# A change to a kernel

A Trainium2 kernel in Tile. Each change is traced through the code before it is run; then its result is given, and at the end why.

## The inputs

From the reference program:

~~~python
D_MODEL = 1024
BATCH = 1
SEQ = 1024
DEPTH = 1
NSA_HEADS = 8
NSA_KV_GROUPS = 2
NSA_HEAD_DIM = 64
CMP_LEN = 32
CMP_STRIDE = 16
CMP_HIDDEN = 128
SLC_LEN = 64
N_SELECT = 16
WINDOW = 512
Q_BLOCK = 128
FORCE_SCORE = 1e4
HGRN_HEADS = 4
HGRN_KEY_DIM = 128
HGRN_VAL_DIM = 128
HGRN_CHUNK = 64
D_FF = -(-8 * D_MODEL // (3 * 256)) * 256
RMS_EPS = 1e-6
NSA_WIDTH = NSA_HEADS * NSA_HEAD_DIM
NSA_KV_WIDTH = NSA_KV_GROUPS * NSA_HEAD_DIM
HGRN_KEY_WIDTH = HGRN_HEADS * HGRN_KEY_DIM
HGRN_VAL_WIDTH = HGRN_HEADS * HGRN_VAL_DIM
MIX_WIDTH = NSA_WIDTH + HGRN_VAL_WIDTH
IN_SIZES = (NSA_WIDTH,) + (NSA_KV_WIDTH,) * 6 + (3 * NSA_HEADS, HGRN_KEY_WIDTH, HGRN_KEY_WIDTH, HGRN_VAL_WIDTH, HGRN_VAL_WIDTH)
IN_WIDTH = sum(IN_SIZES)
kernel_name = 'nsa_hgrn2_hybrid_layer'
_drawn_inputs = setup_inputs
def setup_inputs(seed: int = 0) -> dict:
    key = jax.random.key(seed)
    k = jax.random.split(key, 17)
    f32 = jnp.float32
    dh = NSA_HEAD_DIM
    def nrm(kk, shape, scale):
        return jax.random.normal(kk, shape, f32) * scale
    return {
        'x': nrm(k[0], (BATCH, SEQ, D_MODEL), 1.0),
        'norm_mix': 1.0 + nrm(k[1], (DEPTH, D_MODEL), 0.02),
        'w_in': nrm(k[2], (DEPTH, D_MODEL, IN_WIDTH), D_MODEL ** -0.5),
        'q_norm': 1.0 + nrm(k[3], (DEPTH, dh), 0.02),
        'k_norm': 1.0 + nrm(k[4], (DEPTH, 3, dh), 0.02),
        'cmp_pos_k': nrm(k[5], (DEPTH, CMP_LEN, dh), 0.5),
        'cmp_pos_v': nrm(k[6], (DEPTH, CMP_LEN, dh), 0.5),
        'cmp_k_w1': nrm(k[7], (DEPTH, CMP_LEN * dh, CMP_HIDDEN), (CMP_LEN * dh) ** -0.5),
        'cmp_k_w2': nrm(k[8], (DEPTH, CMP_HIDDEN, dh), CMP_HIDDEN ** -0.5),
        'cmp_v_w1': nrm(k[9], (DEPTH, CMP_LEN * dh, CMP_HIDDEN), (CMP_LEN * dh) ** -0.5),
        'cmp_v_w2': nrm(k[10], (DEPTH, CMP_HIDDEN, dh), CMP_HIDDEN ** -0.5),
        'hgrn_lb_logits': nrm(k[11], (DEPTH + 1, HGRN_KEY_WIDTH), 0.5),
        'hgrn_o_norm': 1.0 + nrm(k[12], (DEPTH, HGRN_VAL_DIM), 0.02),
        'w_out': nrm(k[13], (DEPTH, MIX_WIDTH, D_MODEL), MIX_WIDTH ** -0.5),
        'norm_ffn': 1.0 + nrm(k[14], (DEPTH, D_MODEL), 0.02),
        'w_gate_up': nrm(k[15], (DEPTH, D_MODEL, 2 * D_FF), D_MODEL ** -0.5),
        'w_down': nrm(k[16], (DEPTH, D_FF, D_MODEL), D_FF ** -0.5),
    }
def setup_inputs(seed=0):
    import zlib
    import numpy as np
    out = dict(_drawn_inputs(seed))
    spreads = {}
    factors = {'norm_mix': 4.07,
     'q_norm': 8.0,
     'k_norm': 8.0,
     'cmp_pos_k': 2.792,
     'hgrn_o_norm': 7.136,
     'norm_ffn': 13.1,
     'cmp_pos_v': 4.645}
    for name, (base, spread) in spreads.items():
        noise = np.random.default_rng([zlib.crc32(name.encode()), seed]).standard_normal(out[name].shape)
        drawn = base * np.exp(spread * noise) if base else spread * noise
        out[name] = jnp.asarray(drawn.astype(out[name].dtype))
    for name, factor in factors.items():
        out[name] = (out[name] * factor).astype(out[name].dtype)
    return out
~~~

## The kernel

This version passes the check below. Parts that the changes do not touch are left out, as marked.

~~~python
from contextlib import ExitStack
import concourse.bass as bass
import concourse.tile as tile
from concourse import mybir
from concourse._compat import with_exitstack
from concourse.masks import make_identity
F32 = mybir.dt.float32
F32R = mybir.dt.float32r
BF16 = mybir.dt.bfloat16
I32 = mybir.dt.int32
U8 = mybir.dt.uint8
AF = mybir.ActivationFunctionType
OP = mybir.AluOpType
AX = mybir.AxisListType
PSUM = bass.MemoryType.PSUM
P = 128
D = 1024
T = 1024
NT = T // P
NK = D // P
DH = 64
HEADS = 8
GROUPS = 2
NCMP = 63
D_FF = 2816
NF = D_FF // P
EPS = 1e-6
FILL = 6.5
PRE = 4
EXTRA = 1
LATE = 4
KEEP = 2
C_Q, C_KC, C_VC, C_KS, C_VS, C_KW, C_VW, C_G, C_HQ, C_HF, C_HI, C_HG = (
    0, 512, 640, 768, 896, 1024, 1152, 1280, 1304, 1816, 2328, 2840)
@with_exitstack
def hybrid_layer(ctx: ExitStack, tc: tile.TileContext, x, x_t, par, w_in, k_norm, pos_k, pos_v,
                 ck_w1, ck_w2, cv_w1, cv_w2, w_out, norm_ffn, w_gu, w_down, cst, hmask, out):
    nc = tc.nc
    V, A, G, PE = nc.vector, nc.scalar, nc.gpsimd, nc.tensor
    const = ctx.enter_context(tc.tile_pool(name="const", bufs=1))
    small = ctx.enter_context(tc.tile_pool(name="small", bufs=2))
    big = ctx.enter_context(tc.tile_pool(name="big", bufs=1))
    wring = ctx.enter_context(tc.tile_pool(name="wring", bufs=8))
    raw = ctx.enter_context(tc.tile_pool(name="raw", bufs=3))
    ps = ctx.enter_context(tc.tile_pool(name="ps", bufs=1, space=PSUM))
    acc_n = [0]
    def acc():
        acc_n[0] ^= 1
        return ps.tile([P, 512], F32, name=f"a{acc_n[0]}", tag=f"a{acc_n[0]}", bufs=1)
    def ps_s():
        return ps.tile([P, 1024], F32, name="ps_s", tag="S", bufs=2)
    six = [0, None]
    def bank6():
        six[0] = (six[0] + 1) % 6
        if six[0] < 2:
            return acc()
        if six[0] % 2 == 0:
            six[1] = ps_s()
        return six[1][:, 512 * (six[0] % 2):512 * (six[0] % 2) + 512]
    def ps_t():
        return ps.tile([P, 512], F32, name="ps_t", tag="T", bufs=2)
    def wpages():
        return (raw.tile([P, 1024], F32, name="wraw", tag="r"), wring.tile([P, 1024], F32R, name="whi", tag="w"),
                wring.tile([P, 1024], F32R, name="wlo", tag="w"))
    def rpage():
        return raw.tile([P, 1024], F32, name="rpage", tag="r")
    def split(hi, lo, src, gain=None):
        if gain is None:
            A.activation(hi, src, AF.Copy)
            V.tensor_tensor(lo, src, hi.bitcast(F32), op=OP.subtract)
        else:
            A.activation(hi, src, AF.Copy, scale=gain)
            V.scalar_tensor_tensor(lo, src, gain, hi.bitcast(F32), op0=OP.mult, op1=OP.subtract)
    def mm3(o, ah, al, bh, bl, first, last):
        PE.matmul(o, ah, bh, start=first, stop=False)
        PE.matmul(o, ah, bl, start=False, stop=False)
        PE.matmul(o, al, bh, start=False, stop=last)
    def rsqrt(y, ss, n, scale, eps, parts=P):
        v = small.tile([P, 64], F32, name="rs_v", tag="rs_v")[:parts, :n]
        t = small.tile([P, 64], F32, name="rs_t", tag="rs_t")[:parts, :n]
        V.tensor_scalar(v, ss, scale, eps, op0=OP.mult, op1=OP.add)
        V.tensor_scalar(t.bitcast(I32), v.bitcast(I32), 1, None, op0=OP.logical_shift_right)
        V.tensor_scalar(y.bitcast(I32), t.bitcast(I32), -1, 0x5F3759DF, op0=OP.mult, op1=OP.add)
        for _ in range(3):
            V.tensor_tensor(t, y, y, op=OP.mult)
            V.scalar_tensor_tensor(t, t, -0.5, v, op0=OP.mult, op1=OP.mult)
            V.scalar_tensor_tensor(y, t, 1.5, y, op0=OP.add, op1=OP.mult)
    ident = const.tile([P, P], F32, name="ident")
    make_identity(nc, ident)
    identb = const.tile([P, P], BF16, name="identb")
    V.tensor_copy(identb, ident)
    par_t = const.tile([P, 18], F32, name="par_t")
    gains = const.tile([P, 24], F32, name="gains")
    lb_a = const.tile([P, 4], F32, name="lb_a")
    lb_b = const.tile([P, 4], F32, name="lb_b")
    gmx = par_t[:, 10:18]
    og = gains[:, 0:1]
    gq = gains[:, 1:2]
    hT_h = big.tile([P, NK, T], F32R, name="hT_h", tag="A1")
    hT_l = big.tile([P, NK, T], F32R, name="hT_l", tag="A2")
    kv1 = big.tile([P, NK, T], F32, name="kv1", tag="KV")
    rs_b = kv1[:, 7, :]
    vtok = kv1[:, 0:4, :].rearrange("p a (b e) -> p (a b) e", b=2)
    p12 = ExitStack()
    gpool = p12.enter_context(tc.tile_pool(name="gpool", bufs=1))
    cmask = gpool.tile([P, 1024], BF16, name="cmask")
    kc_st = gpool.tile([P, 256], F32R, name="kc_st")
    vc_st = gpool.tile([P, GROUPS, P], F32R, name="vc_st")
    vc_up = gpool.tile([P, GROUPS, P], F32R, name="vc_up")
    valid = gpool.tile([P, 1], F32, name="valid")
    kgain = gpool.tile([P, 3, DH], F32, name="kgain")
    gates = gpool.tile([P, NT, 24], F32, name="gates")
    rs_q = gpool.tile([P, 64], F32, name="rs_q")
    rsx = gpool.tile([P, NT], F32, name="rsx")
    rsh = gpool.tile([P, NT], F32, name="rsh")
    mixers = ExitStack()
    gmix = gpool.tile([P, 4, T], F32, name="gmix")
    qtok = gpool.tile([P, NT, 512], F32, name="qtok")
    xpool = mixers.enter_context(tc.tile_pool(name="xpool", bufs=1))
    hm = xpool.tile([P, 7, 2, 64], U8, name="hm")
    swap = xpool.tile([P, P], F32, name="swap")
    G.memset(swap, 0.0)
    G.affine_select(swap, swap, pattern=[[1, P]], compare_op=OP.not_equal, fill=1.0, base=1 - P, channel_multiplier=1)
    w_in3 = w_in[0].rearrange("(c p) n -> p c n", p=P)
    def in_load(cols, ncols, c0, c1):
        pages = [w[:, :(c1 - c0) * ncols].rearrange("p (c n) -> p c n", n=ncols) for w in wpages()]
        o = 0
        for s, w in cols:
            nc.sync.dma_start(pages[0][:, :, o:o + w], w_in3[:, c0:c1, s:s + w])
            o += w
        return c0, c1, *pages
    def in_split(loaded, ncols):
        parts = {}
        for c0, c1, r, hi, lo in loaded:
            split(hi, lo, r)
            for c in range(c0, c1):
                parts[c] = (hi[:, c - c0, :], lo[:, c - c0, :])
        return parts
    def in_units(cols, ncols, cuts=(0, 4, 8)):
        parts = {}
        for c0, c1 in zip(cuts, cuts[1:]):
            parts.update(in_split([in_load(cols, ncols, c0, c1)], ncols))
        return parts
    def tok_group(parts, ncols, evac, order=range(NT), bank=acc):
        for t in order:
            a = bank()
            for c in range(NK):
                wh, wl = parts[c]
                mm3(a[:, :ncols], hT_h[:, c, t * P:(t + 1) * P], hT_l[:, c, t * P:(t + 1) * P], wh, wl,
                    c == 0, c == NK - 1)
            evac(t, a)
    def tok_group4(parts, ncols, evac, order, bank):
        banks = [bank() for _ in order]
        for c0 in (0, 4):
            for a, t in zip(banks, order):
                for c in range(c0, c0 + 4):
                    wh, wl = parts[c]
                    mm3(a[:, :ncols], hT_h[:, c, t * P:(t + 1) * P], hT_l[:, c, t * P:(t + 1) * P], wh, wl,
                        c == 0, c == NK - 1)
                if c0:
                    evac(t, a)
    def dim_tile(parts, j, evac):
        for hf in range(2):
            a = acc()
            sl = slice(hf * 512, (hf + 1) * 512)
            for c in range(NK):
                wh, wl = parts[c]
                mm3(a, wh[:, j * P:(j + 1) * P], wl[:, j * P:(j + 1) * P], hT_h[:, c, sl], hT_l[:, c, sl],
                    c == 0, c == NK - 1)
            evac(hf, a)
    def norm_stats(src, junk):
        ss = small.tile([P, 1], F32, name="n_ss", tag="n_ss")
        rs = small.tile([P, 1], F32, name="n_rs", tag="n_rs", bufs=NT)
        A.activation(junk, src, AF.Square, accum_out=ss)
        rsqrt(rs, ss, 1, 1.0 / D, EPS)
        return rs
    with tc.tile_pool(name="p0", bufs=1) as p0:
        ones = p0.tile([P, 1], F32, name="ones")
        V.memset(ones, 1.0)
        ssx = p0.tile([P, NT], F32, name="ssx")
        nc.sync.dma_start(par_t, par)
        def x_stats(t):
            xn = p0.tile([P, D], F32, name="xn", tag="xn", bufs=2)
            nc.sync.dma_start(xn, x[0, t * P:(t + 1) * P, :])
            A.activation(xn, xn, AF.Square, accum_out=ssx[:, t:t + 1])
        six[0], six[1] = 1, None
        banks = [ps_t(), acc(), acc(), ps_t()] + [bank6() for _ in range(4)]
        for c in range(NK):
            xt = p0.tile([P, T], F32, name="xt", tag="xt", bufs=3)
            if c % 2 == 0:
                r, hi, lo = (w.rearrange("p (two n) -> p two n", two=2) for w in wpages())
            cuts = (0, 512, T) if c == 0 else (0, T)
            for a, b in zip(cuts, cuts[1:]):
                nc.sync.dma_start(xt[:, a:b], x_t[c * P:(c + 1) * P, a:b])
                if a == 0 and c < 2:
                    nc.sync.dma_start(r[:, c], w_in3[:, c, C_HI:C_HI + 512])
                elif a == 0 and c % 2 == 0:
                    nc.sync.dma_start(r, w_in3[:, c:c + 2, C_HI:C_HI + 512])
                split(hT_h[:, c, a:b], hT_l[:, c, a:b], xt[:, a:b], gmx[:, c:c + 1])
                if a == 0:
                    split(hi[:, c % 2], lo[:, c % 2], r[:, c % 2])
            for t in range(NT):
                mm3(banks[t], hT_h[:, c, t * P:(t + 1) * P], hT_l[:, c, t * P:(t + 1) * P], hi[:, c % 2], lo[:, c % 2],
                    c == 0, c == NK - 1)
                if c == NK - 1:
                    A.activation(vtok[:, t, :], banks[t], AF.Copy)
        for t in range(NT):
            x_stats(t)
        rsqrt(rsx, ssx, NT, 1.0 / D, EPS)
        V.tensor_scalar(rsh, rsx, 0.5, None, op0=OP.mult)
        for k in range(2):
            pt = ps_t()
            for t in range(4):
                PE.transpose(pt[:, t * P:(t + 1) * P], rsx[:, 4 * k + t:4 * k + t + 1].broadcast_to([P, P]), ident)
            A.activation(rs_b[:, 512 * k:512 * (k + 1)], pt, AF.Copy)
        for t in range(NT):
            G.tensor_scalar(vtok[:, t, :], vtok[:, t, :], rsx[:, t:t + 1], ones, op0=OP.mult, op1=OP.mult)
        c0 = p0.tile([P, 1024], F32, name="c0", tag="xn", bufs=2)
        nc.sync.dma_start(c0, cst[:, 0:1024])
        V.tensor_copy(cmask, c0)
        nc.sync.dma_start(valid, cst[:, 1024:1025])
        c1 = p0.tile([P, 1024], F32, name="c1", tag="xn", bufs=2)
        nc.sync.dma_start(c1[:, :896], hmask)
        V.tensor_copy(hm.rearrange("p l e n -> p (l e n)"), c1[:, :896])
        nc.sync.dma_start(kgain, k_norm.broadcast_to([P, 3, DH]))
        V.tensor_scalar(og, par_t[:, 8:9], 0.5, None, op0=OP.mult)
        V.tensor_scalar(gq, par_t[:, 9:10], 0.125, None, op0=OP.mult)
        l0, l1, mx, e, den = par_t[:, 0:4], par_t[:, 4:8], gains[:, 4:8], gains[:, 8:16], gains[:, 16:20]
        V.tensor_tensor(mx, l0, l1, op=OP.max)
# ... lines 230 to 236 left out
        V.tensor_scalar(lb_b, lb_b, 0.5, 0.5, op0=OP.mult, op1=OP.add)
    def across(first, dims):
        return bass.AP(tensor=first.tensor, offset=first.offset, ap=[list(first.ap[0])] + dims)
    def hgrn_head(h, hp, fp, qp, kp):
# ... lines 241 to 245 left out
        a3 = At.rearrange("p (c t) -> p c t", c=NT)
        V.tensor_tensor(a3, sd.rearrange("p (c t) -> p c t", c=NT),
                        ident[:, None, :].broadcast_to([P, NT, P]), op=OP.mult)
        V.tensor_tensor(qp, qp, fp, op=OP.mult)
# ... lines 250 to 273 left out
        tot = small.tile([P, NT], F32, name="tot", tag="tot")
# ... lines 275 to 293 left out
        ss = small.tile([P, NT], F32, name="o_ss", tag="o_ss")
        rs = small.tile([P, NT], F32, name="o_rs", tag="o_rs")
# ... lines 296 to 298 left out
        V.tensor_tensor(rs, rs, rsx, op=OP.mult)
# ... lines 300 to 306 left out
    def queries(k, order=range(NT), parts=None):
        def ev(t, a):
            A.activation(qtok[:, t, k * 256:(k + 1) * 256], a[:, :256], AF.Copy, scale=rsx[:, t:t + 1])
        parts = parts or in_units([(C_Q + 256 * k, 256)], 256)
        tok_group(parts, 256, ev, order)
        return parts
    with tc.tile_pool(name="hg", bufs=2) as hp:
        def gate_pair(h):
            gparts = in_units([(C_HG + h * P, 256)], 256)
            def ev_g(t, a):
                o = gmix[:, h:h + 2, t * P:(t + 1) * P]
                a3 = a[:, 0:256].rearrange("p (h n) -> p h n", h=2)
                A.activation(o, a3, AF.Tanh, scale=rsh[:, t:t + 1])
                V.scalar_tensor_tensor(o, o, 1.0, a3, op0=OP.add, op1=OP.mult)
            tok_group(gparts, 256, ev_g)
        def head(h):
            fp = hp.tile([P, T], F32, name="fp")
            qp = hp.tile([P, T], F32, name="qp")
            kp = hp.tile([P, T], F32, name="kp")
            parts = in_units([(C_HQ + h * P, P), (C_HF + h * P, P)], 256)
            def ev_q(hf, a):
                sl = slice(hf * 512, (hf + 1) * 512)
                V.tensor_tensor(qp[:, sl], a, rs_b[:, sl], op=OP.mult)
                A.activation(kp[:, sl], qp[:, sl], AF.Tanh, scale=0.5)
                V.scalar_tensor_tensor(qp[:, sl], kp[:, sl], 1.0, qp[:, sl], op0=OP.add, op1=OP.mult)
            def ev_f(hf, a):
                sl = slice(hf * 512, (hf + 1) * 512)
                V.tensor_tensor(fp[:, sl], a, rs_b[:, sl], op=OP.mult)
                A.activation(fp[:, sl], fp[:, sl], AF.Tanh, scale=0.5)
                V.tensor_scalar(kp[:, sl], fp[:, sl], -1.0, 1.0, op0=OP.mult, op1=OP.add)
                V.tensor_scalar(kp[:, sl], kp[:, sl], lb_a[:, h:h + 1], None, op0=OP.mult)
                V.tensor_scalar(fp[:, sl], fp[:, sl], lb_a[:, h:h + 1], lb_b[:, h:h + 1], op0=OP.mult, op1=OP.add)
            dim_tile(parts, 0, ev_q)
            dim_tile(parts, 1, ev_f)
            hgrn_head(h, hp, fp, qp, kp)
        gate_pair(0)
        head(0)
        head(1)
        gate_pair(2)
        head(2)
        head(3)
        def ev_c(t, a):
            A.activation(kcv[t // 4].rearrange("p (t n) -> p t n", n=256)[:, t % 4], a[:, 0:256], AF.Copy,
                         scale=rsx[:, t:t + 1])
        kcv = kv1[:, 4, :], kv1[:, 7, :]
        tok_group(in_units([(C_KC, 256)], 256), 256, ev_c)
        queries(0)
    dram = ctx.enter_context(tc.tile_pool(name="dram", bufs=1, space=bass.MemoryType.DRAM))
    x1_d = dram.tile([T, D], F32, name="x1_d")
    act_d = dram.tile([D_FF, T], F32, name="act_d")
    hq = [(t, n) for t in range(NT) for n in range(2)]
    def out_half(k0):
        parts = []
        for c in range(k0, k0 + 4):
            r, hi, lo = wpages()
            nc.sync.dma_start(r, w_out[0, c * P:(c + 1) * P, :])
            split(hi, lo, r)
            parts.append((hi, lo))
        return parts
    def out_tile(parts, t, n, mh, ml, bank):
        sl = slice(n * 512, (n + 1) * 512)
        a = bank()
        for c in range(4):
            wh, wl = parts[c]
            mm3(a, mh[:, c * P:(c + 1) * P], ml[:, c * P:(c + 1) * P], wh[:, sl], wl[:, sl], c == 0, c == 3)
        V.tensor_tensor(x1[:, t, sl], a, x1[:, t, sl], op=OP.add)
    def mixhl():
        return rpage().bitcast(F32R).rearrange("p (two n) -> p two n", two=2)
    def bank_f():
        return ps.tile([P, 512], F32, name="a1", tag="a1", bufs=1)
    mixed = {}
    def mix_parts(src):
        m = mixhl()
        mh, ml = (m[:, i].rearrange("p (c n) -> p c n", c=4) for i in range(2))
        V.tensor_copy(mh, src)
        V.tensor_tensor(ml, src, mh.bitcast(F32), op=OP.subtract)
        return m[:, 0], m[:, 1]
    def hgrn_out(t, n, bank=bank_f):
        if n == 0 and t:
            mixed[t] = mix_parts(gmix[:, :, t * P:(t + 1) * P])
        out_tile(w_b, t, n, *mixed[t], bank)
    with tc.tile_pool(name="cp", bufs=1) as cp:
        kcn = cp.tile([P, GROUPS, P], F32R, name="kcn")
# ... lines 390 to 393 left out
        def comp_gather(which):
            w1, w2, pos = ((ck_w1, ck_w2, pos_k), (cv_w1, cv_w2, pos_v))[which]
            w1t = cp.tile([P, 16, P], F32, name="w1t", tag="w1t")
            nc.sync.dma_start(w1t, w1[0].rearrange("(l p) n -> p l n", p=P))
            w2t = cp.tile([P, DH], F32, name="w2t", tag="w2t", bufs=2)
            nc.sync.dma_start(w2t, w2[0])
            post = cp.tile([16, P], F32, name="post", tag="post")
            nc.sync.dma_start(post, pos[0].rearrange("(l two) d -> l (two d)", two=2))
            kk = cp.tile([P, 16, P], F32, name="kk", tag="kk")
# ... lines 403 to 405 left out
            def ev(hf, a):
                for g in range(GROUPS):
                    for odd in range(2):
                        src = a[g * DH:(g + 1) * DH, :].rearrange("p (n l two) -> p two l n", l=8, two=2)[:, odd]
                        k3 = kk[odd * DH:(odd + 1) * DH, :, g * NCMP:(g + 1) * NCMP]
                        n0, n1 = 32 * hf, min(32 * hf + 32, NCMP)
                        A.activation(k3[:, 0:8, n0:n1], src[:, :, 0:n1 - n0], AF.Copy)
                        m0 = max(n0 - 1, 0)
                        V.tensor_copy(k3[:, 8:16, m0:32 * hf + 31], src[:, :, m0 + 1 - n0:32])
# ... lines 415 to 427 left out
        def comp_gelu(ph):
            bias = cp.tile([P, 1], F32, name="bias", tag="bias", bufs=2)
            V.tensor_copy(bias, ph[:, 126:127])
            u = cp.tile([P, 128], F32, name="u", tag="u", bufs=2)[:, 0:126]
            w = cp.tile([P, 128], F32, name="w", tag="w", bufs=2)[:, 0:126]
# ... lines 433 to 440 left out
        def comp_out(which, w, w2t):
# ... lines 442 to 445 left out
            if which == 0:
                n = cp.tile([P, GROUPS, DH], F32, name="n", tag="post")
# ... lines 448 to 450 left out
                ss = cp.tile([P, 2], F32, name="ss", tag="ss")
                rs = cp.tile([P, 2], F32, name="rs", tag="rs")
# ... lines 453 to 462 left out
        def comp_keys():
            pk = ps_t()
            for g in range(GROUPS):
                PE.transpose(pk[:, g * P:(g + 1) * P], kcn[:, g, :].bitcast(F32), ident)
            V.tensor_copy(kc_st[:, 0:128].rearrange("p (g n) -> p g n", g=GROUPS),
                          pk[:, 0:256].rearrange("p (g n) -> p g n", g=GROUPS)[:, :, 0:64])
# ... lines 469 to 476 left out
        kv2 = big.tile([P, NK, T], F32R, name="kv2", tag="KV")
        kst = {(b, g): kv2[:, 2 * b + g, :] for b in range(2) for g in range(GROUPS)}
        vst = [kv2[:, 4 + 2 * b:6 + 2 * b, :].rearrange("p a (t g e) -> p (a t) g e", t=4, g=GROUPS) for b in range(2)]
        ssq = small.tile([P, 64], F32, name="ssq", tag="ssq", bufs=1)
        for t in range(NT):
            jq = cp.tile([P, 512], F32, name="jq", tag="kraw", bufs=2)
# ... lines 483 to 485 left out
        def keys_out(b, hf, kd):
            for g in range(GROUPS):
                pt = ps_t()
                for t in range(4):
                    PE.transpose(pt[:, t * P:(t + 1) * P], kd[:, t, g, :].bitcast(F32), ident)
                A.activation(kst[b, g][:, hf * 512:(hf + 1) * 512], pt, AF.Copy)
        turned = None
        for b in (1, 0):
            ncols = (256, 280)[b]
            parts = in_units([((C_KS, C_KW)[b], ncols)], ncols, ((0, 4, 8), (0, 3, 6, 8))[b])
            for hf in range(2):
                kraw = cp.tile([P, 4, GROUPS, DH], F32, name="kraw", tag="kraw", bufs=2)
                kd = cp.tile([P, 4, GROUPS, P], F32R, name="kd", tag=("w1t", "kk")[hf])
                def ev(t, a, b=b, kraw=kraw):
                    a3 = a[:, 0:256].rearrange("p (k g d) -> p k g d", k=2, g=GROUPS)
                    r1 = rsx[:, t:t + 1]
                    A.activation(kraw[:, t % 4], a3[:, 0], AF.Copy, scale=r1)
                    vh = vst[b][:, t, :, 0:DH]
                    A.activation(vh, a3[:, 1], AF.Copy, scale=r1)
                    V.scalar_tensor_tensor(vst[b][:, t, :, DH:P], a3[:, 1], r1, vh.bitcast(F32), op0=OP.mult,
                                           op1=OP.subtract)
                    if b == 1:
                        A.activation(gates[:, t, :], a[:, 256:280], AF.Tanh, scale=rsh[:, t:t + 1])
# ... lines 509 to 513 left out
                if b == 0 and hf == 1:
                    x1 = big.tile([P, NT, D], F32, name="x1", tag="A1")
# ... lines 516 to 525 left out
                ss = small.tile([P, 8], F32, name="k_ss", tag="k_ss")
                rs = small.tile([P, 8], F32, name="k_rs", tag="k_rs")
# ... lines 528 to 537 left out
        V.tensor_scalar(gates, gates, 0.5, 0.5, op0=OP.mult, op1=OP.add)
    mixers.close()
    pbig = big.tile([P, 8, 1024], F32, name="pbig", tag="A2")
    pflat = pbig.rearrange("p a n -> p (a n)")
    with tc.tile_pool(name="at", bufs=1) as at:
        g_bc = at.tile([P, D], F32, name="g_bc")
# ... lines 544 to 561 left out
        def bank_t():
            return bank4s() if free[0] else ps_t()
        turns = [0, None]
        def bank4s():
            turns[0] = (turns[0] + 1) % 4
            if turns[0] < 2:
                return ps_t()
            if turns[0] == 2:
                turns[1] = ps_s()
            return turns[1][:, 512 * (turns[0] - 2):512 * (turns[0] - 1)]
        def bank_o():
            return ps.tile([P, 512], F32, name="a0", tag="a0", bufs=1)
        def segs(n):
            return [(0, n)] if n <= 512 else [(0, n // 2), (n // 2, n // 2)]
        def prep(qb):
# ... lines 577 to 580 left out
            for g in range(GROUPS):
# ... lines 582 to 584 left out
                q = at.tile([P, 2, 4, P], F32R, name="q", tag="q", bufs=3)
# ... lines 586 to 600 left out
            nm = small.tile([P, HEADS], F32, name="c_nm", tag="c_nm")
            den = small.tile([P, HEADS], F32, name="c_den", tag="c_den")
# ... lines 603 to 617 left out
        def score(qb, g, b, qs):
# ... lines 619 to 622 left out
            for r in range(4):
# ... lines 624 to 642 left out
                nm = small.tile([P, 1], F32, name="nm", tag="nm", bufs=4)
                den = small.tile([P, 1], F32, name="den", tag="den", bufs=4)
# ... lines 645 to 652 left out
        def values(qb, g, b, kb0, wts, o):
            for kb in range(kb0, qb + 1):
                pt = bank_t()
                i = kb - kb0 if b == 0 or qb < 4 else 0 if kb == kb0 else 1 if kb == qb else kb - kb0 + 1
                c0 = i * P
                for r in range(4):
                    PE.transpose(pt[:, r * P:(r + 1) * P], wts[r][:, c0:c0 + P], ident)
                ph = at.tile([P, 2, 512], F32R, name="ph", tag="ph", bufs=2)
                A.activation(ph[:, 0], pt, AF.Copy)
                V.tensor_tensor(ph[:, 1], pt, ph[:, 0].bitcast(F32), op=OP.subtract)
                PE.matmul(o, vst[b][:, kb, g, :], ph[:, 0], start=b == 0 and kb == kb0, stop=False)
                PE.matmul(o, vst[b][:, kb, g, :], ph[:, 1], start=False, stop=False)
        def finish(qb, g, pc3, o):
# ... lines 666 to 669 left out
            ph = at.tile([P, 2, 512], F32R, name="ph", tag="ph", bufs=2)
# ... lines 671 to 679 left out
            f = at.tile([P, 2, P], F32, name="fold", tag="fold")
# ... lines 681 to 690 left out
        w_t, load = None, 0
# ... lines 692 to 722 left out
    opA = big.tile([P, 2, 2, 4, 512], F32R, name="opA", tag="A2")
    opB = big.tile([P, 2, 2, 4, 512], F32R, name="opB", tag="KV")
    ff = ctx.enter_context(tc.tile_pool(name="ff", bufs=1))
    opC = ff.tile([P, 3, 2, 4, 512], F32R, name="opC", tag="opC")
    b11, b21, b22, t1o, t2o, t3o, t4o = (opA[:, 0], opA[:, 1], opB[:, 0], opB[:, 1], opC[:, 0], opC[:, 1], opC[:, 2])
    bank_i = [0]
    def bank4():
        bank_i[0] = (bank_i[0] + 1) % 4
        if bank_i[0] < 2:
            return ps_t()
        return acc()
    def operand(op, src, t):
        pt = bank4()
        for c in range(4):
            PE.transpose(pt[:, c * P:(c + 1) * P], src[:, c * P:(c + 1) * P], ident)
        pv = pt.rearrange("p (c n) -> p c n", c=4)
        hs = op[:, 0, :, t * P:(t + 1) * P]
        A.activation(hs, pv, AF.Copy)
        V.tensor_tensor(op[:, 1, :, t * P:(t + 1) * P], pv, hs.bitcast(F32), op=OP.subtract)
    w_gu3 = w_gu[0].rearrange("(c p) n -> p c n", p=P)
    ring = [4, None]
    def bank8():
        i = ring[0]
        ring[0] = (i + 1) % 8
        if i < 2:
            return acc()
        if i < 4:
            return ps_t()
        if i % 2 == 0:
            ring[1] = ps_s()
        return ring[1][:, 512 * (i % 2):512 * (i % 2) + 512]
    def product(src, op):
        o = bank8()
        w = wring.tile([P, 2, 512], F32R, name="wop", tag="w")
        split(w[:, 0], w[:, 1], src)
        for c in range(4):
            sl = slice(c * P, (c + 1) * P)
            mm3(o, w[:, 0, sl], w[:, 1, sl], op[:, 0, c], op[:, 1, c], c == 0, c == 3)
        return o
    def epage():
        return ff.tile([P, 512], F32, name="epage", tag="e", bufs=2)
    def gate_up_a(f):
        a = {}
        for j in range(2):
            r = rpage() if f * j != 1 else None
            for k in range(2):
                a[k, j] = r[:, 512 * k:512 * (k + 1)] if r is not None else epage()
                nc.sync.dma_start(a[k, j].rearrange("p (c n) -> p c n", c=4),
                                  w_gu3[:, 4 * j:4 * j + 4, k * D_FF + f * P:k * D_FF + (f + 1) * P])
        return a, product(a[0, 0], b11), product(a[0, 1], b21)
    def gate_up_sum(f, o1, o2):
        p1, c11 = (tmp[:, 4 * (f % 2) + i] for i in range(2))
        A.activation(p1, o1, AF.Copy)
        V.tensor_tensor(c11, o2, p1, op=OP.add)
    def gate_up_s1(f, a):
        s1 = tmp[:, 8 + f % 2] if f else ff.tile([P, 512], F32, name="s1", tag="d", bufs=5)
        G.tensor_tensor(s1, a[1, 0], a[1, 1], op=OP.add)
        G.tensor_tensor(a[1, 0], a[0, 0], a[1, 0], op=OP.subtract)
        return s1
    dif = {}
    def pair_a(t):
        operand(b22, x1[:, t + 4, 512:1024], t)
        if t == 3:
            V.tensor_tensor(x1[:, 7, 0:512], x1[:, 7, 0:512], x1[:, 3, 0:512], op=OP.subtract)
        operand(t1o, x1[:, t + 4, 0:512], t)
    def pair_d(t):
        xa, xb = x1[:, t, :], x1[:, t + 4, :]
        d = dif[t] = [ff.tile([P, 512], F32, name=f"d{i}", tag="d", bufs=5) for i in range(3)]
        (G if t < 3 else V).tensor_tensor(d[0], xb[:, 512:1024], xb[:, 0:512], op=OP.subtract)
        G.tensor_tensor(d[1], d[0], xa[:, 0:512], op=OP.subtract)
        G.tensor_tensor(d[2], xa[:, 512:1024], d[0], op=OP.subtract)
    def pair_b(t):
        for i, op in enumerate((t2o, t3o, t4o)):
            operand(op, dif[t][i], t)
# ... lines 797 to 809 left out
    tmp = big.tile([P, 16, 512], F32, name="tmp", tag="A1")
    def gate_up_b(f, a, s1):
        u2, c11, u3, c22 = (tmp[:, 4 * (f % 2) + i] for i in range(4))
        q = product(s1, t1o)
        G.tensor_tensor(s1, s1, a[0, 0], op=OP.subtract)
        V.tensor_tensor(u2, product(s1, t2o), u2, op=OP.add)
        G.tensor_tensor(a[0, 1], a[0, 1], s1, op=OP.subtract)
        V.tensor_tensor(u3, product(a[1, 0], t3o), u2, op=OP.add)
        V.tensor_tensor(c22, q, u3, op=OP.add)
        V.tensor_tensor(u2, q, u2, op=OP.add)
        V.tensor_tensor(u3, product(a[1, 1], t4o), u3, op=OP.add)
        V.tensor_tensor(u2, product(a[0, 1], b22), u2, op=OP.add)
        for hf, (gt, up) in enumerate(((c11, u3), (u2, c22))):
            th = ff.tile([P, 512], F32, name="th", tag="d", bufs=5)
# ... lines 824 to 836 left out
    NH = NF // 2
    act_a = big.tile([P, 16, 512], F32, name="act_a", tag="A2")
    act_b = big.tile([P, 16, 512], F32, name="act_b", tag="KV")
    act_c = ff.tile([P, 24, 512], F32, name="act_c", tag="opC")
    pages = ([act_a[:, i] for i in range(16)] + [act_b[:, i] for i in range(16)] + [act_c[:, i] for i in range(24)])
    a11, a12, a21, a22, tw = (pages[NH * i:NH * (i + 1)] for i in range(5))
    res = big.tile([P, 16, 512], F32, name="res", tag="A1")
    p1, v5, u4, c11 = (res[:, 4 * i:4 * i + 4] for i in range(4))
    def act_load(first, n, f, hf):
        tl, o = (act_a, first) if first < 16 else (act_b, first - 16) if first < 32 else (act_c, first - 32)
        nc.sync.dma_start(tl[:, o:o + n], act_d[f * P:(f + n) * P, hf * 512:(hf + 1) * 512].rearrange(
            "(i p) n -> p i n", p=P))
    act_plan = [(0, 2, 0, 0), (2, 2, 2, 0), (4, 3, 4, 0), (7, 4, 7, 0),
                (11, 3, 11, 0), (14, 2, 14, 0), (16, 3, 16, 0), (19, 3, 19, 0),
                (22, 4, 0, 1), (33, 3, 11, 1), (26, 3, 4, 1), (36, 4, 14, 1), (29, 3, 7, 1), (32, 1, 10, 1),
                (40, 4, 18, 1)]
    def w_pair(i, kh, nh):
        n = min(2, NH - i)
        r = rpage().rearrange("p (two n) -> p two n", two=2)
        f = kh * NH + i
        nc.sync.dma_start(r[:, :n], w_down[0, f * P:(f + n) * P, nh * 512:(nh + 1) * 512].rearrange(
            "(i p) n -> p i n", p=P))
        return [r[:, j] for j in range(n)]
    def parts_of(src):
        w = wring.tile([P, 2, 512], F32R, name="wop", tag="w")
        split(w[:, 0], w[:, 1], src)
        return w[:, 0], w[:, 1]
    def x_page(tok, nh, t):
        e = ff.tile([P, 512], F32, name="x_page", tag="d", bufs=5)
        row = (4 * tok + t) * P
        nc.sync.dma_start(e, x1_d[row:row + P, nh * 512:(nh + 1) * 512])
        return e
    def put(tok, nh, t, src):
        row = (4 * tok + t) * P
        nc.sync.dma_start(out[0, row:row + P, nh * 512:(nh + 1) * 512], src)
    def product4(acts, weights, done):
        o = [bank8() for _ in range(4)]
        last = []
        for i in range(NH):
            (ah, al), (wh, wl) = parts_of(acts(i)), parts_of(weights(i))
            last.append((ah, al, wh, wl))
            if i < NH - 2:
                for t in range(4):
                    mm3(o[t], ah[:, t * P:(t + 1) * P], al[:, t * P:(t + 1) * P], wh, wl, i == 0, False)
        for t in ((0, 2, 1, 3)):
            for i in range(NH - 2, NH):
                ah, al, wh, wl = last[i]
                mm3(o[t], ah[:, t * P:(t + 1) * P], al[:, t * P:(t + 1) * P], wh, wl, False, i == NH - 1)
            done(t, o[t])
    def loaded(kh, nh):
        cur = []
        def get(i):
            if i % 2 == 0:
                cur[:] = w_pair(i, kh, nh)
            return cur[i % 2]
        return get
    def plan(n):
        for _ in range(n):
            if act_plan:
                act_load(*act_plan.pop(0))
    plan(4)
    b11w, b12w, b21w, b22w = loaded(0, 0), loaded(0, 1), loaded(1, 0), loaded(1, 1)
    def acts1(i):
        if i >= 3 and i % 2:
            plan(1)
        return a11[i]
    def done1(t, o):
        A.activation(p1[:, t], o, AF.Copy)
        G.tensor_tensor(c11[:, t], p1[:, t], x_page(0, 0, t), op=OP.add)
    product4(acts1, b11w, done1)
    def acts2(i):
        plan(1)
        return a12[i]
    def done2(t, o):
        V.tensor_tensor(c11[:, t], o, c11[:, t], op=OP.add)
        put(0, 0, t, c11[:, t])
    product4(acts2, b21w, done2)
    def acts5(i):
        V.tensor_tensor(a21[i], a21[i], a22[i], op=OP.add)
        return a21[i]
    def weights5(i):
        b12 = b12w(i)
        G.tensor_tensor(tw[i], b12, b11w(i), op=OP.subtract)
        return tw[i]
    def done5(t, o):
        A.activation(v5[:, t], o, AF.Copy)
    product4(acts5, weights5, done5)
    def acts6(i):
        V.tensor_tensor(a21[i], a21[i], a11[i], op=OP.subtract)
        return a21[i]
    def weights6(i):
        G.tensor_tensor(tw[i], b22w(i), tw[i], op=OP.subtract)
        return tw[i]
    def done6(t, o):
        V.tensor_tensor(p1[:, t], o, p1[:, t], op=OP.add)
        G.tensor_tensor(u4[:, t], p1[:, t], v5[:, t], op=OP.add)
        G.tensor_tensor(u4[:, t], u4[:, t], x_page(0, 1, t), op=OP.add)
    product4(acts6, weights6, done6)
    def acts7(i):
        V.tensor_tensor(a11[i], a22[i], a21[i], op=OP.subtract)
        return a11[i]
    def weights7(i):
        b11 = b11w(i)
        G.tensor_tensor(b11, tw[i], b11, op=OP.subtract)
        return b11
    def done7(t, o):
        V.tensor_tensor(p1[:, t], o, p1[:, t], op=OP.add)
        G.tensor_tensor(v5[:, t], v5[:, t], p1[:, t], op=OP.add)
        G.tensor_tensor(v5[:, t], v5[:, t], x_page(1, 1, t), op=OP.add)
        put(1, 1, t, v5[:, t])
        G.tensor_tensor(p1[:, t], p1[:, t], x_page(1, 0, t), op=OP.add)
    product4(acts7, weights7, done7)
    def acts3(i):
        G.tensor_tensor(a12[i], a12[i], a21[i], op=OP.subtract)
        return a12[i]
    def done3(t, o):
        V.tensor_tensor(u4[:, t], o, u4[:, t], op=OP.add)
        put(0, 1, t, u4[:, t])
    product4(acts3, b22w, done3)
    def weights4(i):
        b21 = b21w(i)
        G.tensor_tensor(b21, tw[i], b21, op=OP.subtract)
        return b21
    def done4(t, o):
        V.tensor_tensor(p1[:, t], p1[:, t], o, op=OP.subtract)
        put(1, 0, t, p1[:, t])
    product4(lambda i: a22[i], weights4, done4)
def _order():
    import numpy as np
    o = np.arange(T).reshape(NT, P)
    o[1::2] = o[1::2, ::-1].copy()
    return o.reshape(T)
def _arrays(inputs):
    import numpy as np
    a = {n: np.asarray(v) for n, v in inputs.items()}
    x = a['x'][:, _order()]
    x_t = x[0].T
    par = np.concatenate([a['hgrn_lb_logits'].reshape(8, P).T, a['hgrn_o_norm'].reshape(1, P).T,
                          np.concatenate([a['q_norm'], a['q_norm']], axis=1).T, a['norm_mix'].reshape(NK, P).T], axis=1)
    cst, hm = _constants()
    rest = ['w_in', 'k_norm', 'cmp_pos_k', 'cmp_pos_v', 'cmp_k_w1', 'cmp_k_w2', 'cmp_v_w1', 'cmp_v_w2', 'w_out',
            'norm_ffn', 'w_gate_up', 'w_down']
    return [(n, np.ascontiguousarray(v)) for n, v in
            [('x', x), ('x_t', x_t), ('par', par)] + [(n, a[n]) for n in rest] + [('cst', cst), ('hmask', hm)]]
# ... lines 981 to 1000 left out
def kernel(**inputs):
# ... lines 1002 to 1007 left out
    for name, a in _arrays(inputs):
        arrays[f"in_{name}_dram"] = a
        args.append(nc.dram_tensor(f"in_{name}_dram", a.shape, _mybir.dt.from_np(a.dtype), kind="ExternalInput").ap())
    args.append(nc.dram_tensor("out_0_dram", (1, T, D), F32, kind="ExternalOutput").ap())
# ... lines 1012 to 1016 left out
~~~

## The check

Each version is built for the chip and then run in the instruction-level simulator with its race detector on. The run must end, and the outputs must be finite and agree with the reference within bounds. A version can fail by a data race, a semaphore race, a deadlock, NaN or inf, wrong values, a read of memory that it has not written, or a refusal by the build. The simulator fills memory that was never written with NaN and refuses most reads of bytes that still belong to an earlier tile. Tile gives a tile its slot at its first write; tiles of one tag take their slots in the order in which the code first writes them, while other ready work may be reordered; a deadlock over slots is found when the kernel is built.

## Change 1, to the kernel above

~~~diff
--- before.py
+++ after.py
@@ -168,6 +168,37 @@
                 mm3(a, wh[:, j * P:(j + 1) * P], wl[:, j * P:(j + 1) * P], hT_h[:, c, sl], hT_l[:, c, sl],
                     c == 0, c == NK - 1)
             evac(hf, a)
+    ring = [4, None]
+    def bank8():
+        i = ring[0]
+        ring[0] = (i + 1) % 8
+        if i < 2:
+            return acc()
+        if i < 4:
+            return ps_t()
+        if i % 2 == 0:
+            ring[1] = ps_s()
+        return ring[1][:, 512 * (i % 2):512 * (i % 2) + 512]
+    def parts_of(src):
+        w = wring.tile([P, 2, 512], F32R, name="wop", tag="w")
+        split(w[:, 0], w[:, 1], src)
+        return w[:, 0], w[:, 1]
+    def split_of(f):
+        return lambda i: parts_of(f(i))
+    def product4(n, acts, weights, done):
+        o = [bank8() for _ in range(4)]
+        last = []
+        for i in range(n):
+            (ah, al), (wh, wl) = acts(i), weights(i)
+            last.append((ah, al, wh, wl))
+            if i < n - 2:
+                for t in range(4):
+                    mm3(o[t], ah[:, t * P:(t + 1) * P], al[:, t * P:(t + 1) * P], wh, wl, i == 0, False)
+        for t in ((0, 2, 1, 3)):
+            for i in range(n - 2, n):
+                ah, al, wh, wl = last[i]
+                mm3(o[t], ah[:, t * P:(t + 1) * P], al[:, t * P:(t + 1) * P], wh, wl, i == 0, i == n - 1)
+            done(t, o[t])
     def norm_stats(src, junk):
         ss = small.tile([P, 1], F32, name="n_ss", tag="n_ss")
         rs = small.tile([P, 1], F32, name="n_rs", tag="n_rs", bufs=NT)
@@ -183,38 +214,118 @@
             xn = p0.tile([P, D], F32, name="xn", tag="xn", bufs=2)
             nc.sync.dma_start(xn, x[0, t * P:(t + 1) * P, :])
             A.activation(xn, xn, AF.Square, accum_out=ssx[:, t:t + 1])
-        six[0], six[1] = 1, None
-        banks = [ps_t(), acc(), acc(), ps_t()] + [bank6() for _ in range(4)]
-        for c in range(NK):
-            xt = p0.tile([P, T], F32, name="xt", tag="xt", bufs=3)
-            if c % 2 == 0:
-                r, hi, lo = (w.rearrange("p (two n) -> p two n", two=2) for w in wpages())
-            cuts = (0, 512, T) if c == 0 else (0, T)
-            for a, b in zip(cuts, cuts[1:]):
-                nc.sync.dma_start(xt[:, a:b], x_t[c * P:(c + 1) * P, a:b])
-                if a == 0 and c < 2:
-                    nc.sync.dma_start(r[:, c], w_in3[:, c, C_HI:C_HI + 512])
-                elif a == 0 and c % 2 == 0:
-                    nc.sync.dma_start(r, w_in3[:, c:c + 2, C_HI:C_HI + 512])
-                split(hT_h[:, c, a:b], hT_l[:, c, a:b], xt[:, a:b], gmx[:, c:c + 1])
-                if a == 0:
-                    split(hi[:, c % 2], lo[:, c % 2], r[:, c % 2])
-            for t in range(NT):
-                mm3(banks[t], hT_h[:, c, t * P:(t + 1) * P], hT_l[:, c, t * P:(t + 1) * P], hi[:, c % 2], lo[:, c % 2],
-                    c == 0, c == NK - 1)
-                if c == NK - 1:
-                    A.activation(vtok[:, t, :], banks[t], AF.Copy)
+        xs = [qtok[:, 2 * c:2 * c + 2, :].rearrange("p a n -> p (a n)") for c in range(4)] + [
+            kv1[:, c, :] for c in range(4, NK)]
+        def xb(half, c):
+            return xs[c][:, 512 * half:512 * (half + 1)]
+        def x_in(half, c):
+            nc.sync.dma_start(xb(half, c), x_t[c * P:(c + 1) * P, 512 * half:512 * (half + 1)])
+            if half == 0:
+                x_split(half, c, gmx[:, c:c + 1])
+            G.tensor_scalar(xb(half, c), xb(half, c), gmx[:, c:c + 1], ones, op0=OP.mult, op1=OP.mult)
+        def x_split(half, c, gain=None):
+            sl = slice(512 * half, 512 * (half + 1))
+            split(hT_h[:, c, sl], hT_l[:, c, sl], xb(half, c), gain)
+        def x_parts(half, c):
+            return tuple(h[:, c, 512 * half:512 * (half + 1)] for h in (hT_h, hT_l))
+        def w_block(kh, nh, ahead=2):
+            cur = []
+            def get(i):
+                if i % 2 == 0:
+                    r = rpage().rearrange("p (two n) -> p two n", two=2)
+                    n0, c0 = (C_HI, C_HG)[nh], 4 * kh + i
+                    for c in range(0, 2, ahead):
+                        nc.sync.dma_start(r[:, c:c + ahead], w_in3[:, c0 + c:c0 + c + ahead, n0:n0 + 512])
+                    cur[:] = [r[:, 0], r[:, 1]]
+                return cur[i % 2]
+            return get
+        sums = p0.tile([P, 4, 512], F32, name="sums")
+        tw = p0.tile([P, 4, 512], F32, name="tw")
+        c11, c21 = ([vtok[:, 4 * k + t, :].rearrange("p (h n) -> p h n", h=4) for t in range(4)] for k in range(2))
+        c12, c22 = ([gmix[:, :, (4 * k + t) * P:(4 * k + t + 1) * P] for t in range(4)] for k in range(2))
+        def o4(o):
+            return o.rearrange("p (h n) -> p h n", h=4)
+        def acts(half, kh, load=True):
+            def get(i):
+                if load:
+                    x_in(half, 4 * kh + i)
+                return x_parts(half, 4 * kh + i)
+            return get
+        def done1(t, o):
+            A.activation(c21[t], o4(o), AF.Copy)
+        def done2(t, o):
+            V.tensor_tensor(c11[t], o4(o), c21[t], op=OP.add)
+        def acts5(i):
+            x_in(1, i)
+            x_in(1, 4 + i)
+            V.tensor_tensor(sums[:, i], xb(1, i), xb(1, 4 + i), op=OP.add)
+            return parts_of(sums[:, i])
+        b11w, b12w, b21w, b22w = w_block(0, 0), w_block(0, 1), w_block(1, 0), w_block(1, 1)
+        def weights5(i):
+            b12 = b12w(i)
+            G.tensor_tensor(tw[:, i], b12, b11w(i), op=OP.subtract)
+            return parts_of(tw[:, i])
+        def done5(t, o):
+            A.activation(c22[t], o4(o), AF.Copy)
+        def acts6(i):
+            x_split(1, i)
+            V.tensor_tensor(sums[:, i], sums[:, i], xb(0, i), op=OP.subtract)
+            return parts_of(sums[:, i])
+        def weights6(i):
+            G.tensor_tensor(tw[:, i], b22w(i), tw[:, i], op=OP.subtract)
+            return parts_of(tw[:, i])
+        def done6(t, o):
+            V.tensor_tensor(c21[t], o4(o), c21[t], op=OP.add)
+            G.tensor_tensor(c12[t], c21[t], c22[t], op=OP.add)
+        def acts7(i):
+            x_split(1, 4 + i)
+            V.tensor_tensor(xb(1, i), xb(1, 4 + i), sums[:, i], op=OP.subtract)
+            return parts_of(xb(1, i))
+        def weights7(i):
+            b11 = b11w(i)
+            G.tensor_tensor(b11, tw[:, i], b11, op=OP.subtract)
+            return parts_of(b11)
+        def gate(c, t):
+            th = xb(t // 4, 4 + t % 4)
+            A.activation(o4(th), c, AF.Tanh, scale=rsh[:, t:t + 1])
+            V.scalar_tensor_tensor(c, o4(th), 1.0, c, op0=OP.add, op1=OP.mult)
+        def done7(t, o):
+            V.tensor_tensor(c21[t], o4(o), c21[t], op=OP.add)
+            V.tensor_tensor(c22[t], c22[t], c21[t], op=OP.add)
+            gate(c22[t], 4 + t)
+        def acts3(i):
+            V.tensor_tensor(xb(0, i), xb(0, 4 + i), sums[:, i], op=OP.subtract)
+            return parts_of(xb(0, i))
+        def done3(t, o):
+            V.tensor_tensor(c12[t], o4(o), c12[t], op=OP.add)
+            gate(c12[t], t)
+        def weights4(i):
+            b21 = b21w(i)
+            G.tensor_tensor(b21, tw[:, i], b21, op=OP.subtract)
+            return parts_of(b21)
+        def v_scale(t):
+            A.activation(vtok[:, t, :], vtok[:, t, :], AF.Copy, scale=rsx[:, t:t + 1])
+        def done4(t, o):
+            V.tensor_tensor(c21[t], c21[t], o4(o), op=OP.subtract)
+            v_scale(4 + t)
+        product4(4, acts(0, 0), split_of(w_block(0, 0, 1)), done1)
+        product4(4, acts(0, 1), split_of(b21w), done2)
+        product4(4, acts5, weights5, done5)
         for t in range(NT):
             x_stats(t)
         rsqrt(rsx, ssx, NT, 1.0 / D, EPS)
         V.tensor_scalar(rsh, rsx, 0.5, None, op0=OP.mult)
+        product4(4, acts6, weights6, done6)
+        product4(4, acts7, weights7, done7)
+        product4(4, acts3, split_of(b22w), done3)
+        product4(4, acts(1, 1, False), weights4, done4)
+        for t in range(4):
+            v_scale(t)
         for k in range(2):
             pt = ps_t()
             for t in range(4):
                 PE.transpose(pt[:, t * P:(t + 1) * P], rsx[:, 4 * k + t:4 * k + t + 1].broadcast_to([P, P]), ident)
             A.activation(rs_b[:, 512 * k:512 * (k + 1)], pt, AF.Copy)
-        for t in range(NT):
-            G.tensor_scalar(vtok[:, t, :], vtok[:, t, :], rsx[:, t:t + 1], ones, op0=OP.mult, op1=OP.mult)
         c0 = p0.tile([P, 1024], F32, name="c0", tag="xn", bufs=2)
         nc.sync.dma_start(c0, cst[:, 0:1024])
         V.tensor_copy(cmask, c0)
@@ -311,14 +422,6 @@
         tok_group(parts, 256, ev, order)
         return parts
     with tc.tile_pool(name="hg", bufs=2) as hp:
-        def gate_pair(h):
-            gparts = in_units([(C_HG + h * P, 256)], 256)
-            def ev_g(t, a):
-                o = gmix[:, h:h + 2, t * P:(t + 1) * P]
-                a3 = a[:, 0:256].rearrange("p (h n) -> p h n", h=2)
-                A.activation(o, a3, AF.Tanh, scale=rsh[:, t:t + 1])
-                V.scalar_tensor_tensor(o, o, 1.0, a3, op0=OP.add, op1=OP.mult)
-            tok_group(gparts, 256, ev_g)
         def head(h):
             fp = hp.tile([P, T], F32, name="fp")
             qp = hp.tile([P, T], F32, name="qp")
@@ -339,10 +442,8 @@
             dim_tile(parts, 0, ev_q)
             dim_tile(parts, 1, ev_f)
             hgrn_head(h, hp, fp, qp, kp)
-        gate_pair(0)
         head(0)
         head(1)
-        gate_pair(2)
         head(2)
         head(3)
         def ev_c(t, a):
@@ -740,17 +841,6 @@
         A.activation(hs, pv, AF.Copy)
         V.tensor_tensor(op[:, 1, :, t * P:(t + 1) * P], pv, hs.bitcast(F32), op=OP.subtract)
     w_gu3 = w_gu[0].rearrange("(c p) n -> p c n", p=P)
-    ring = [4, None]
-    def bank8():
-        i = ring[0]
-        ring[0] = (i + 1) % 8
-        if i < 2:
-            return acc()
-        if i < 4:
-            return ps_t()
-        if i % 2 == 0:
-            ring[1] = ps_s()
-        return ring[1][:, 512 * (i % 2):512 * (i % 2) + 512]
     def product(src, op):
         o = bank8()
         w = wring.tile([P, 2, 512], F32R, name="wop", tag="w")
@@ -759,6 +849,7 @@
             sl = slice(c * P, (c + 1) * P)
             mm3(o, w[:, 0, sl], w[:, 1, sl], op[:, 0, c], op[:, 1, c], c == 0, c == 3)
         return o
+    ring[:] = [4, None]
     def epage():
         return ff.tile([P, 512], F32, name="epage", tag="e", bufs=2)
     def gate_up_a(f):
@@ -857,10 +948,6 @@
         nc.sync.dma_start(r[:, :n], w_down[0, f * P:(f + n) * P, nh * 512:(nh + 1) * 512].rearrange(
             "(i p) n -> p i n", p=P))
         return [r[:, j] for j in range(n)]
-    def parts_of(src):
-        w = wring.tile([P, 2, 512], F32R, name="wop", tag="w")
-        split(w[:, 0], w[:, 1], src)
-        return w[:, 0], w[:, 1]
     def x_page(tok, nh, t):
         e = ff.tile([P, 512], F32, name="x_page", tag="d", bufs=5)
         row = (4 * tok + t) * P
@@ -869,20 +956,6 @@
     def put(tok, nh, t, src):
         row = (4 * tok + t) * P
         nc.sync.dma_start(out[0, row:row + P, nh * 512:(nh + 1) * 512], src)
-    def product4(acts, weights, done):
-        o = [bank8() for _ in range(4)]
-        last = []
-        for i in range(NH):
-            (ah, al), (wh, wl) = parts_of(acts(i)), parts_of(weights(i))
-            last.append((ah, al, wh, wl))
-            if i < NH - 2:
-                for t in range(4):
-                    mm3(o[t], ah[:, t * P:(t + 1) * P], al[:, t * P:(t + 1) * P], wh, wl, i == 0, False)
-        for t in ((0, 2, 1, 3)):
-            for i in range(NH - 2, NH):
-                ah, al, wh, wl = last[i]
-                mm3(o[t], ah[:, t * P:(t + 1) * P], al[:, t * P:(t + 1) * P], wh, wl, False, i == NH - 1)
-            done(t, o[t])
     def loaded(kh, nh):
         cur = []
         def get(i):
@@ -903,14 +976,14 @@
     def done1(t, o):
         A.activation(p1[:, t], o, AF.Copy)
         G.tensor_tensor(c11[:, t], p1[:, t], x_page(0, 0, t), op=OP.add)
-    product4(acts1, b11w, done1)
+    product4(NH, split_of(acts1), split_of(b11w), done1)
     def acts2(i):
         plan(1)
         return a12[i]
     def done2(t, o):
         V.tensor_tensor(c11[:, t], o, c11[:, t], op=OP.add)
         put(0, 0, t, c11[:, t])
-    product4(acts2, b21w, done2)
+    product4(NH, split_of(acts2), split_of(b21w), done2)
     def acts5(i):
         V.tensor_tensor(a21[i], a21[i], a22[i], op=OP.add)
         return a21[i]
@@ -920,7 +993,7 @@
         return tw[i]
     def done5(t, o):
         A.activation(v5[:, t], o, AF.Copy)
-    product4(acts5, weights5, done5)
+    product4(NH, split_of(acts5), split_of(weights5), done5)
     def acts6(i):
         V.tensor_tensor(a21[i], a21[i], a11[i], op=OP.subtract)
         return a21[i]
@@ -931,7 +1004,7 @@
         V.tensor_tensor(p1[:, t], o, p1[:, t], op=OP.add)
         G.tensor_tensor(u4[:, t], p1[:, t], v5[:, t], op=OP.add)
         G.tensor_tensor(u4[:, t], u4[:, t], x_page(0, 1, t), op=OP.add)
-    product4(acts6, weights6, done6)
+    product4(NH, split_of(acts6), split_of(weights6), done6)
     def acts7(i):
         V.tensor_tensor(a11[i], a22[i], a21[i], op=OP.subtract)
         return a11[i]
@@ -945,14 +1018,14 @@
         G.tensor_tensor(v5[:, t], v5[:, t], x_page(1, 1, t), op=OP.add)
         put(1, 1, t, v5[:, t])
         G.tensor_tensor(p1[:, t], p1[:, t], x_page(1, 0, t), op=OP.add)
-    product4(acts7, weights7, done7)
+    product4(NH, split_of(acts7), split_of(weights7), done7)
     def acts3(i):
         G.tensor_tensor(a12[i], a12[i], a21[i], op=OP.subtract)
         return a12[i]
     def done3(t, o):
         V.tensor_tensor(u4[:, t], o, u4[:, t], op=OP.add)
         put(0, 1, t, u4[:, t])
-    product4(acts3, b22w, done3)
+    product4(NH, split_of(acts3), split_of(b22w), done3)
     def weights4(i):
         b21 = b21w(i)
         G.tensor_tensor(b21, tw[i], b21, op=OP.subtract)
@@ -960,7 +1033,7 @@
     def done4(t, o):
         V.tensor_tensor(p1[:, t], p1[:, t], o, op=OP.subtract)
         put(1, 0, t, p1[:, t])
-    product4(lambda i: a22[i], weights4, done4)
+    product4(NH, split_of(lambda i: a22[i]), split_of(weights4), done4)
 def _order():
     import numpy as np
     o = np.arange(T).reshape(NT, P)
~~~

### Trace

**Step 1. The hunks in order.**
- New helpers before `norm_stats`: `ring`, `bank8`, `parts_of`, `split_of` and `product4(n, ...)`. PSUM tags a0/a1, T, S; SBUF tag "w".
- The p0 body: eight chunk passes over `x_t` and C_HI become seven block products over C_HI and C_HG. x lives in `qtok` and `kv1[:, 4:8]`, results in `vtok` and `gmix`. `sums` and `tw` are new, `xt` goes, and the GpSimd `vtok` scaling becomes `v_scale`.
- `gate_pair` and its two calls go.
- The later `ring`/`bank8` definitions become `ring[:] = [4, None]`. The later `parts_of` and `product4` go, and seven calls gain `NH` and `split_of`.

**Step 2. Is the algebra right?** A is x times gain (token halves by chunk halves). B is w_in (chunk halves by HI, HG).
- P1 = A11·B11 goes to c21. P2 = A12·B21 gives c11 = P1+P2.
- P5 = (A21+A22)(B12−B11) goes to c22.
- P6 uses S2 = S1−A11 and T2 = B22−T1. It gives c21 = P1+P6 and c12 = c21+P5.
- P7: `xb(1, 4 + i)` minus `sums` is A22−A21−A22+A11 = A11−A21. T2−B11 = B22−B12. c21 += P7, then c22 = P5+c21.
- P3: A12−S2 times B22 completes c12.
- P4: A22(T2−B21), and c21 −= P4.

Expanding gives c22 = A21·B12+A22·B22, and c21 = A21·B11+A22·B21. All four blocks are correct.

**Step 3. Does each x block still hold the expected data?** `qtok[:, 2*c:2*c+2]` for c = 0..3 covers pages 0..7, and `kv1[:, 4..7]` holds chunks 4..7.
- First trip: `x_in(0,0)` loads, splits with gain into hT, then GpSimd multiplies in place. By P2, i=3, all of half 0 is in hT and gained in `xs`.
- `acts5(i)` loads and gains both half-1 chunks. `acts6(i)` runs `x_split(1, i)` before `acts7(i)` overwrites `xb(1, i)`. `acts7(i)` splits chunk 4+i before its subtraction.
- `acts3(i)` overwrites `xb(0, i)`, last read in `acts6(i)`.
- P4 reads hT half 1, chunks 4..7, all written in `acts7`.

Without gain the split forms fl(x·g)−hi, the same value as the fused form. The later `ones` factor is 1. hT is complete before `head(0)`.

**Step 4. Can the gate scratch destroy something?** `gate(c22[t], 4+t)` uses `xb(1, 4+t)`. Its readers in `acts7(0..3)` are all issued before any `done7`. `gate(c12[t], t)` uses `xb(0, 4+t)`, read by `acts3(0..3)` earlier. `rs_b` is `kv1[:, 7]`, overlapping chunk 7, but its writes follow all seven products. The tracked write-after-read covers it.

**Step 5. Are results in the layout that readers use?** c11 is vtok 0..3 and c21 vtok 4..7. c12/c22 are `gmix[:, :, (4k+t)*P:...]`, shape [128,4,128]. For token tile t, column h·128+n of HG lands at `gmix[:, h, t*P + n]`, as `gate_pair` put it. The value is (tanh(a·rsh)+1)·a, as before. `rsx` and `rsh` are made after P5, before `done7` uses `rsh` and `done4` uses `rsx`. Each vtok tile is scaled once: 4..7 in `done4` after the last subtraction, 0..3 after P4. Here c11 is no longer read raw.

**Step 6. PSUM banks.** `ring` starts at 4. P1 takes both halves of two S tiles. P2 takes a, a, T, T; P5 S; P6 a/T; P7 S; P3 a/T; P4 S. Seven products make 28 calls, and the state is reset before `product`. Each S half is 512 fp32 = 2048 bytes, one bank. The Trainium skill's PSUM page says a starting matmul clears bits only in its own bank, so the halves are independent. Within a product, i=0 starts every bank and i=1 continues; i=2,3 run per t in order 0, 2, 1, 3. `i == 0` in the last loop never holds for n=4 or 11. i=3 stops.

Does `acc` parity shift? Before: 2+16 calls. Now: 6. Both are even. `six` enters later code at 0 rather than 5. The next index is 1, an `acc`, so `six[1]` is not used while None. A later four-bank group may take 5, 0, 1, 2: the second half of the prior S tile, then a new S tile whose slot frees from an evacuated one. No cycle arises from that rotation; the hidden call lines cannot be checked further.

**Step 7. Rings of SBUF.** Tag "w" has 8 slots. P5 takes two per i, and the final loop holds four, from i=2,3. The earlier ones free after matmuls already issued. Tag "r" has 3 slots: `weights5` at i=0 takes pages for b12 and b11; i=1 reuses them; i=2 takes the third and then the first b12 page, whose readers precede. `weights7` and `weights4` edit their own page in place. Reused getters reload at i=0. No held page needs a fourth slot.

**Step 8. Space, in bytes per partition.**
- Const: 512+256+96+96+32+32 = 1024.
- Small, printed tags: about 2304.
- Big: 98304. wring: 32768. raw: 12288.
- gpool: 2048+3·1024+32+768+768+256+32+32+16384+16384 = 39776.
- xpool: 896+512 = 1408.

Sum: 187872. New p0: 32+32+8192 (xn)+8192 (sums)+8192 (tw) = 24640. Total: 212512 against about 208 KiB = 212992. The margin is small and hidden tiles may add to the common part. The passing `cp` pool sits over the same outer pools: kcn 1024, w1t 8192, w2t 512, post 512, kk 8192, bias 64, u 1024, w 1024, ss and rs 64, kraw 4096 = 24704. That exceeds 24640 and it fits. So p0 fits, unless the hidden lines 230–236 allocate in p0; they cannot be read.

**Step 9. Operand legality.** GpSimd touches xb, tw, weight pages, c21, c22 and c12, all SBUF. The PSUM reads by Vector have one PSUM input each. `G.tensor_scalar` has two fp32 [P,1] scalars, `gmx` and `ones`, both written beforehand. ScalarE takes `rsx[:, t:t+1]` as scale, as elsewhere. Weight columns reach 2840+512 = 3352, equal to IN_WIDTH. `ahead=1` issues two one-chunk DMAs that fill both halves.

**Step 10. Names and the tail.** `tw`, `c11`, `done1`, `acts5` and others are rebound later, but the p0 closures have all run by then. `parts_of` and `product4` depend on `wring` and `bank8`, which are not rebound. With `split_of`, the tail evaluates `parts_of(acts(i))` then `parts_of(weights(i))`, as before. Visible calls to `gate_pair` are all gone.

Could hgrn_head use `qtok` or `gmix[:, 2:4]` as scratch? x in qtok is dead after p0. The gates for heads 2 and 3, however, now stand in gmix during heads 0 and 1. hgrn_head is partly hidden, so this cannot be closed; nothing printed writes them.

**Step 11. Precision.** The recombination adds and subtracts fp32 blocks a few times the size of the result, with three-term split products. Error grows by a small factor only, and the compressed-key inputs stay the same.

**Step 12. Weighing.** No fault follows from a printed line. The riskiest access is the reuse of xb as operand, scratch and finally `rs_b`. It closes because `rs_b` is written after all products and `x_split(1, 4 + i)` precedes the gates. The remaining doubts are the space margin, bounded by `cp`, and hidden scratch use in hgrn_head. The forecast is a pass.

Verdict before the run: it passes the check (chance of passing: 86 in 100).

### Result

The version passed the check.

## Why change 1 passed

A near version deadlocked:

~~~text
DeadlockException: Deadlock detected!
Tile tmp_8047 (needed by I-8148, InstTensorTensor from kernel.py::868) is waiting for a slot of tag 'A1' of pool 'big' (bufs=1); all of that tag's slots are held by x1_3621.
Tile ps_t_8005 (needed by I-8006, InstMatmult from kernel.py::837) is waiting for a slot of tag 'T' of pool 'ps' (bufs=2); all of that tag's slots are held by ps_t_7970, ps_t_7986.
Tile rpage_8386 (needed by I-8387, InstDMACopy from kernel.py::859) is waiting for a slot of tag 'r' of pool 'raw' (bufs=3); all of that tag's slots are held by rpage_7963, rpage_8247, rpage_8250.
[cut]
~~~

From that version to this one (the hunks that bear on the fault; 9 others are left out):

~~~diff
--- before.py
+++ after.py
@@ -849,4 +850,5 @@
             mm3(o, w[:, 0, sl], w[:, 1, sl], op[:, 0, c], op[:, 1, c], c == 0, c == 3)
         return o
+    ring[:] = [4, None]
     def epage():
         return ff.tile([P, 512], F32, name="epage", tag="e", bufs=2)
~~~

`product4` now calls `bank8` inside p0: seven products of four calls, 28 in all. Starting from 4, `ring[0]` ends at (4 + 28) mod 8 = 0. In the kernel before the change, `ring = [4, None]` stood just before `product` and had no earlier user. The added `ring[:] = [4, None]` restores that start, so the first four gate/up products take halves of S tiles, leaving a0, a1 and T to `bank4` for `operand`.

The near version lacks that line. From 0, its first four products take a0/a1 and then both T slots. `gate_up_sum`, which evacuates a product, writes `tmp`, and `tmp` shares tag A1 (bufs=1) with `x1`. `operand` must still read `x1`, through transposes that need T.

The message shows these waits. `tmp_8047` waits on `x1_3621`; its line, 868, works out to the first `G.tensor_tensor` of `gate_up_s1`, which writes another part of the same `tmp`, so `gate_up_sum` cannot write its part either. `ps_t_8005`, needed by a matmult whose line works out to the transpose in `operand`, waits on `ps_t_7970` and `ps_t_7986`. The message does not name their writers, and the call order is left out. Their numbers are 16 apart, which fits `product`: two tiles, two instructions of `split` and twelve matmuls. So they are taken to be product outputs. The `rpage` wait likely follows.

The rule, from the message and the code: a slot's release must not depend on a tile that is waiting for that slot. The other differing lines were not run separately.

On a chip. No chip run of this version is shown, and a pass in the simulator leaves that open.

The trace in hindsight. Step 6 came nearest, counting "28 calls, and the state is reset before `product`". It neither derived the end value 0 nor asked what starting there would do to T, `x1` and `tmp`, so the real risk went unexamined. Its cycle check concerned `six` only.

Step 8's sums recount: 187872 + 24640 = 212512, and `cp` gives 24704.

Step 12 picked `xb` reuse as riskiest, while the near run points to the ring.

The pass settles, for the simulator, the doubts on space (lines 230 to 236) and on scratch use in the partly hidden `hgrn_head`. Step 11's precision claim was an estimate, and step 6's later `six` rotation rested partly on left-out calls.

To carry over. When a bank-rotation helper with persistent state gains an earlier user, compute the state it hands to the old user, and check that the banks it then picks are not needed by work that must finish before those banks can be evacuated.
